# A change to a kernel

A Trainium2 kernel in Tile for eight cores. Each change is traced through the code before it is run; then its result is given, and at the end why.

## The inputs

From the reference program:

~~~python
D_MODEL = 1024
BATCH = 1
SEQ = 512
DEPTH = 1
CHUNK = 64
Q_BLOCK = 128
GLA_HEADS = 4
GLA_DK = 64
GLA_DV = 128
GLA_LOWRANK = 16
GLA_TAU = 16.0
FOX_HEADS = 8
FOX_HD = 64
D_FF = 2816
CONV_W = 3
EPS = 1e-6
GLA_WIDTH = GLA_HEADS * GLA_DV
FOX_WIDTH = FOX_HEADS * FOX_HD
IN_SPLITS = (GLA_HEADS * GLA_DK, GLA_HEADS * GLA_DK, GLA_WIDTH, GLA_WIDTH, GLA_LOWRANK,
             FOX_WIDTH, FOX_WIDTH, FOX_WIDTH, FOX_HEADS, D_MODEL, D_MODEL)
IN_COLS = sum(IN_SPLITS)
IN_OFFSETS = tuple(int(v) for v in np.cumsum(IN_SPLITS)[:-1])
kernel_name = 'hybrid_gla_fox_convffn_block'
_drawn_inputs = setup_float32
def setup_float32(seed: int = 0) -> dict:
    key = jax.random.key(0)
    ks = jax.random.split(key, 20)
    L = DEPTH
    nrm = jax.random.normal
    return {
        'x': nrm(ks[0], (BATCH, SEQ, D_MODEL), jnp.float32),
        'norm_mix_g': 1.0 + 0.02 * nrm(ks[1], (L, D_MODEL), jnp.float32),
        'w_in': nrm(ks[2], (L, D_MODEL, IN_COLS), jnp.float32) * D_MODEL ** -0.5,
        'gla_alpha_w2': nrm(ks[3], (L, GLA_LOWRANK, GLA_HEADS * GLA_DK), jnp.float32) * GLA_LOWRANK ** -0.5,
        'gla_alpha_b': 0.1 * nrm(ks[4], (L, GLA_HEADS * GLA_DK), jnp.float32),
        'gla_out_norm_g': 1.0 + 0.02 * nrm(ks[5], (L, GLA_WIDTH), jnp.float32),
        'fox_forget_b': 3.0 + nrm(ks[6], (L, FOX_HEADS), jnp.float32),
        'fox_q_norm_g': 1.0 + 0.02 * nrm(ks[7], (L, FOX_HD), jnp.float32),
        'fox_k_norm_g': 1.0 + 0.02 * nrm(ks[8], (L, FOX_HD), jnp.float32),
        'gate_b': 0.1 * nrm(ks[9], (L, 2, D_MODEL), jnp.float32),
        'w_gla_branch': nrm(ks[10], (L, GLA_WIDTH, D_MODEL), jnp.float32) * GLA_WIDTH ** -0.5,
        'w_fox_branch': nrm(ks[11], (L, FOX_WIDTH, D_MODEL), jnp.float32) * FOX_WIDTH ** -0.5,
        'w_out': nrm(ks[12], (L, D_MODEL, D_MODEL), jnp.float32) * D_MODEL ** -0.5,
        'norm_ffn_g': 1.0 + 0.02 * nrm(ks[13], (L, D_MODEL), jnp.float32),
        'w_up': nrm(ks[14], (L, D_MODEL, 2 * D_FF), jnp.float32) * D_MODEL ** -0.5,
        'conv_w': nrm(ks[15], (L, CONV_W, D_FF), jnp.float32) * CONV_W ** -0.5,
        'conv_b': 0.02 * nrm(ks[16], (L, D_FF), jnp.float32),
        'w_down': nrm(ks[17], (L, D_FF, D_MODEL), jnp.float32) * D_FF ** -0.5,
        'norm_final_g': 1.0 + 0.02 * nrm(ks[18], (D_MODEL,), jnp.float32),
    }
def setup_float32(seed=0):
    import zlib
    import numpy as np
    out = dict(_drawn_inputs(seed))
    spreads = {}
    factors = {'norm_mix_g': 3.38,
     'gla_alpha_b': 3.805,
     'gla_out_norm_g': 8.0,
     'fox_q_norm_g': 8.0,
     'fox_k_norm_g': 8.0,
     'gate_b': 3.737,
     'norm_ffn_g': 11.284,
     'conv_b': 16.702,
     'norm_final_g': 8.444}
    for name, (base, spread) in spreads.items():
        noise = np.random.default_rng([zlib.crc32(name.encode()), seed]).standard_normal(out[name].shape)
        drawn = base * np.exp(spread * noise) if base else spread * noise
        out[name] = __import__('jax').numpy.asarray(drawn.astype(out[name].dtype))
    for name, factor in factors.items():
        out[name] = (out[name] * factor).astype(out[name].dtype)
    return out
def setup_inputs():
    return {k: jnp.asarray(v).astype(jnp.bfloat16) for k, v in setup_float32(0).items()}
~~~

## The kernel

This version passes the check below.

~~~python
import numpy as np
from concourse import bass, mybir
from concourse.libnrt import CoreAddress, get_dma_mask_from_physical, logical_to_physical_core_id
from concourse.masks import make_identity
FP = mybir.dt.float32
BF = mybir.dt.bfloat16
U8 = mybir.dt.uint8
AF = mybir.ActivationFunctionType
ALU = mybir.AluOpType
ENG = mybir.EngineType
GROUPS = [list(range(8))]
ALL8 = ("core_a", "core_b", "hbm")
PAIRS = ("core_a", "core_b")
EPS = 1e-6
FT = (128, 128, 96)
def input_shard_spec():
    return {
        "x": (None, ALL8, None),
        "gla_alpha_w2": (None, None, PAIRS),
        "gla_alpha_b": (None, PAIRS),
        "gla_out_norm_g": (None, PAIRS),
        "fox_forget_b": (None, ALL8),
        "conv_w": (None, None, ALL8),
        "conv_b": (None, ALL8),
    }
def kernel(tc, ins, outs):
    nc = tc.nc
    out = outs[0]
    act = nc.scalar.activation
    vec = nc.vector
    pool = nc.gpsimd
    mm = nc.tensor.matmul
    ld = nc.sync.dma_start
    la = nc.scalar.dma_start
    with (
        tc.sbuf_pool(name="sb", bufs=1) as sb,
        tc.psum_pool(name="ps", bufs=8) as pp,
        tc.manual_schedule(engines={ENG.PE, ENG.SP, ENG.Pool, ENG.DVE, ENG.Activation}),
    ):
        def T(name, shape, dt=BF):
            return sb.tile(shape, dt, name=name)
        def F32(cols=512, parts=128):
            t = sb.tile([128, 512], FP, name="f32", tag="f32", bufs=11)
            return t[:parts, 0:cols]
        def PS(shape=(128, 512), dt=FP):
            return pp.tile(list(shape), dt, name="bank", tag="bank")
        evx = T("evx", [128, 2, 4, 8, 64])
        evgate = [T(f"evgate{i}", [128, 8, 64]) for i in range(2)]
        evg = T("evg", [128, 8, 64])
        evs = T("evs", [64, 8, 128])
        evf = T("evf", [128, 8, 64])
        evh = T("evh", [128, 4, 8, 2, 64])
        evhg = T("evhg", [128, 8, 512])
        evr = T("evr", [128, 8, 64], FP)
        evu = [T(f"evu{i}", [128, 8, 128]) for i in range(3)]
        fin = T("fin", [128, 8, 518], mybir.dt.uint16)
        outst = T("outst", [128, 4, 2, 512])
        wrm = T("wrm", [128, 512])
        vec.memset(wrm[:], 1.0)
        xsl = T("xsl", [64, 1024])
        ld(out=xsl[:], in_=ins["x"][0])
        nc.scalar.preload_act_table_set("natural_log_exp_and_others")
        cg = T("cg", [8, 128])
        la(out=cg[:], in_=ins["norm_mix_g"].rearrange("o (k p) -> (o k) p", p=128))
        wi = ins["w_in"][0].rearrange("(k p) c -> p k c", p=128)
        wff = T("wff", [128, 8, 81])
        la(out=wff[:, :, 65:81], in_=wi[:, :, 1536:1552])
        ident = T("ident", [128, 128])
        make_identity(nc, ident[:])
        w2d = T("w2d", [17, 64])
        pid = nc.sync.partition_id()
        hp = pid // 2
        def wload(dst, off, n):
            return ld(out=dst, in_=wi[:, :, bass.ds(off, n)])
        col = lambda a: a.rearrange("o p -> p o")
        wgv = T("wgv", [128, 8, 128])
        wgqk = T("wgqk", [128, 8, 128])
        wfqk = T("wfqk", [128, 8, 128])
        wgr = T("wgr", [128, 8, 128])
        wgt = T("wgt", [128, 8, 256])
        c1 = T("c1", [128, 3])
        cgate = T("cgate", [128, 2])
        c2 = T("c2", [12, 128])
        c2a = T("c2a", [8, 128])
        pmask = T("pmask", [128, 3], FP)
        par = np.zeros((2, 128, 3), np.float32)
        par[0, 0:64, 0] = 1.0
        par[1, 64:128, 0] = 1.0
        par[0, :, 1] = 1.0
        par[1, :, 2] = 1.0
        ptab = nc.inline_tensor(par, name="parity")
        wload(wfqk[:, :, 0:64], pid * 64 + 1552, 64)
        wload(wfqk[:, :, 64:128], pid * 64 + 2064, 64)
        wload(wff[:, :, 1:65], pid * 64 + 2576, 64)
        wload(wff[:, :, 0:1], pid + 3088, 1)
        wfb = T("wfb", [128, 4, 1024])
        wgb = T("wgb", [128, 4, 1024])
        wo = T("wo", [128, 8, 1024])
        vec.memset(c2[:], 0.0)
        wu = T("wu", [128, 8, 2, 352])
        def load_rest(first):
            gated(wload(wgqk[:, :, 0:64], hp * 64, 64), first)
            wload(wgqk[:, :, 64:128], hp * 64 + 256, 64)
            wload(wgv[:], hp * 128 + 512, 128)
            ld(out=pmask[:], in_=ptab[bass.ds(pid % 2, 1), :, :].rearrange("o p f -> (o p) f"))
            wload(wgr[:], hp * 128 + 1024, 128)
            ld(out=cgate[:], in_=ins["gate_b"][0].rearrange("g c -> (g c)")[bass.ds(pid * 256, 256)].rearrange("(i p) -> p i", p=128))
            wload(wgt[:], pid * 256 + 3096, 256)
            ld(out=c2a[:], in_=ins["norm_ffn_g"].rearrange("o (k p) -> (o k) p", p=128))
            ld(out=wfb[:], in_=ins["w_fox_branch"][0].rearrange("(k p) c -> p k c", p=128))
            load_wgb(0)
            load_wgb(1)
            load_wo(0, 1)
        def load_wgb(h):
            return ld(out=wgb[:, 2 * h:2 * h + 2], in_=ins["w_gla_branch"][0].rearrange("(k p) c -> p k c", p=128)[:, 2 * h:2 * h + 2])
        def load_c2():
            for i in range(3):
                ld(out=c2[3 * i:3 + 3 * i, :FT[i]], in_=ins["conv_w"][0, :, i * 128:i * 128 + FT[i]])
                ld(out=c2[9 + i:10 + i, :FT[i]], in_=ins["conv_b"][:, i * 128:i * 128 + FT[i]])
        def load_wo(a, n):
            v = slice(a, a + 2 * n - 1, 2)
            return ld(out=wo[:, v], in_=ins["w_out"][0].rearrange("(k p) c -> p k c", p=128)[:, v])
        def load_wu(j, lo=0, hi=352):
            wuv = ins["w_up"][0].rearrange("(k p) c -> p k c", p=128)
            return ld(out=wu[:, :, j, lo:hi], in_=wuv[:, :, bass.ds(pid * 352 + j * 2816 + lo, hi - lo)])
        wd = T("wd", [128, 3, 8, 512])
        wdv = ins["w_down"][0].rearrange("(r f) c -> f r c", r=8)
        gz = T("gz", [128, 512])
        def load_gz():
            ld(out=gz[:], in_=ins["norm_final_g"].rearrange("(o c) -> o c", o=1)[:, bass.ds((pid % 2) * 512, 512)].to_broadcast([128, 512]))
        def gated(i, first):
            tc.add_manual_dep(i.ins, first.ins.name, mybir.DependencyInfo(mybir.DependencyClass.Sync, mybir.DependencyReason.DATA), reason="dma turn")
        def load_wd(i, first=None, rs=slice(0, 8), lo=0, hi=512):
            op = ld(out=wd[:FT[i], i, rs, lo:hi], in_=wdv[i * 128:i * 128 + FT[i], rs, bass.ds((pid % 2) * 512 + lo, hi - lo)])
            if first is not None:
                gated(op, first)
        pc = T("pc", [128, 4], FP)
        vec.memset(pc[:, 0:1], EPS)
        vec.memset(pc[0:64, 1:2], 1.0)
        vec.memset(pc[64:128, 1:2], -1.0)
        vec.memset(pc[0:64, 2:3], float(np.log(0.125)))
        vec.memset(pc[64:128, 2:3], 0.0)
        vec.memset(pc[:, 3:4], -0.5)
        epsc = pc[:, 0:1]
        ones = T("ones", [128, 128])
        vec.memset(ones[:], 1.0)
        blk2 = T("blk2", [128, 128])
        vec.memset(blk2[:], 0.0)
        vec.memset(blk2[0:64, 0:64], 1.0)
        vec.memset(blk2[64:128, 64:128], 1.0)
        zer = T("zer", [128, 128])
        vec.memset(zer[:], 0.0)
        scb = T("scb", [128, 2, 128])
        vec.memset(scb[:], 0.0)
        glrT = T("glrT", [17, 256])
        vec.memset(glrT[:], 1.0)
        gmf = T("gmf", [128, 128])
        pool.affine_select(gmf[:], blk2[:], [[1, 128]], ALU.is_ge, 0.0, base=0, channel_multiplier=-1)
        um = T("um", [128, 128])
        pool.affine_select(um[:], ones[:], [[1, 128]], ALU.is_ge, 0.0, base=0, channel_multiplier=-1)
        tri = T("tri", [128, 128])
        pool.affine_select(tri[:], zer[:], [[-1, 128]], ALU.is_ge, 1e30, base=0, channel_multiplier=1)
        ublk = T("ublk", [128, 128], FP)
        vec.tensor_scalar(ublk[:], gmf[:], -1.0 / 16, None, op0=ALU.mult)
        gm = T("gm", [128, 2, 128], U8)
        vec.tensor_copy(gm[:], gmf[:].unsqueeze(1).to_broadcast([128, 2, 128]))
        sendg = T("sendg", [128, 2, 256])
        pool.memset(sendg[:], 0.0)
        cgf = T("cgf", [128, 8], FP)
        c2f = T("c2f", [128, 12], FP)
        g2f = T("g2f", [128, 8], FP)
        s3 = lambda a: a.rearrange("p (s t) -> p s t", t=64)
        kb = lambda c: c.unsqueeze(2).to_broadcast([128, c.shape[1], 64])
        shared = [evx[:], evgate[0][:], evgate[1][:], evg[:], evs[:], evf[:], evh[:], evr[:], fin[:]] + [e[:] for e in evu]
        with (
            tc.collective(replica_groups=GROUPS, shared_outs=shared, sems=23) as cc,
        ):
            def bcast(i, dst, src, **kw):
                inc = cc.remote_dma_broadcast_einops(dst, src, remote_sem=cc.sems[i], **kw)
                cc.wait_inc(cc.sems[i], inc, acquire=[dst])
            def a2a(i, dst, src):
                bcast(i, dst, src, rearrange="R p S f -> S p R f")
            def ag(i, dst, src):
                bcast(i, dst, src, repeat="R p f -> S p R f")
            wbank = PS()
            def warm(n, cols=512, p=None):
                p = PS() if p is None else p
                for _ in range(n):
                    mm(p[:, 0:cols], lhsT=wrm[:, 0:128], rhs=wrm[:, 0:cols], start=True, stop=True)
            warm(4, p=wbank)
            warm(1, 256, p=wbank)
            pcg = PS([128, 8], BF)
            nc.tensor.transpose(pcg[:], cg[:], ident[0:8, 0:8])
            pxs = PS([128, 8, 64], BF)
            for k in range(8):
                nc.tensor.transpose(pxs[:, k, :], xsl[:, k * 128:(k + 1) * 128], ident[0:64, 0:64])
            warm(1, p=wbank)
            warm(1, 256, p=wbank)
            st = T("st", [64, 4], FP)
            junk = T("junk", [64, 2, 512])
            act(junk[:, 0], xsl[:, 0:512], AF.Square, accum_out=st[:, 0:1])
            vec.tensor_tensor_reduce(junk[:, 1], xsl[:, 512:1024], xsl[:, 512:1024], 1.0 / 1024, EPS, ALU.mult, ALU.add, accum_out=st[:, 1:2])
            vec.tensor_copy(cgf[:], pcg[:])
            act(st[:, 2:3], st[:, 0:1], AF.Ln, bias=st[:, 1:2], scale=1.0 / 1024)
            act(st[:, 3:4], st[:, 2:3], AF.Exp, scale=-0.5)
            la(out=w2d[0:16, :], in_=ins["gla_alpha_w2"][0])
            la(out=w2d[16:17, :], in_=ins["gla_alpha_b"][0:1, :])
            la(out=c1[:, 0:1], in_=ins["fox_forget_b"][0:1, :].to_broadcast([128, 1]))
            la(out=c1[0:64, 1:2], in_=col(ins["fox_q_norm_g"]))
            la(out=c1[64:128, 1:2], in_=col(ins["fox_k_norm_g"]))
            la(out=c1[:, 2:3], in_=col(ins["gla_out_norm_g"]))
            xg = T("xg", [128, 8, 64], FP)
            vec.tensor_tensor(xg[:, 0:4], pxs[:, 0:4], kb(cgf[:, 0:4]), op=ALU.mult)
            dgx = T("dgx", [64, 64])
            vec.tensor_scalar(dgx[:], ident[0:64, 0:64], st[:, 3:4], None, op0=ALU.mult)
            vec.tensor_tensor(xg[:, 4:8], pxs[:, 4:8], kb(cgf[:, 4:8]), op=ALU.mult)
            prs = PS([128, 64])
            mm(prs[:], lhsT=ones[0:64], rhs=dgx[:], start=True, stop=True)
            hs = T("hs", [128, 2, 4, 64])
            for q in range(4):
                h, a = q // 2, 2 * (q % 2)
                hs_op = vec.tensor_tensor(hs[:, h, a:a + 2], xg[:, 2 * q:2 * q + 2], prs[:].unsqueeze(1).to_broadcast([128, 2, 64]), op=ALU.mult)
                bcast((0, 1, 18, 15)[q], evx[:, h, a:a + 2], hs[:, h, a:a + 2], repeat="R p k t -> S p k R t")
            load_rest(hs_op)
            pdv = nc.vector.partition_id()
            half_dve = (pdv % 2) * 256
            res_dve = (pdv % 2) * 2048 + (pdv // 2) * 256
            xs = T("xs", [128, 8, 64])
            vec.tensor_copy(xs[:], pxs[:])
            hk = lambda k: evx[:, k // 4, k % 4].rearrange("p r t -> p (r t)")
            hkt = lambda k, t: hk(k)[:, t * 128:(t + 1) * 128]
            warm(3, p=wbank)
            ppe = nc.tensor.partition_id()
            half_pe = (ppe % 2) * 256
            even_pe = (ppe // 2) * 256
            warm(4, p=wbank)
            hx = lambda k: hk(k)[:, bass.ds(half_pe, 256)]
            hxt = lambda k, t: hk(k)[:, bass.ds(half_pe + t * 128, 128)]
            def part(p, w, c0, ks, half=False, n=128):
                for k in ks:
                    mm(p[:], lhsT=w[:, k, c0:c0 + n], rhs=hx(k) if half else hk(k), start=(k == 0), stop=(k == 7))
            def proj(w, c0=0, half=False):
                p = PS([128, 256 if half else 512])
                part(p, w, c0, range(8), half)
                return p
            c1f = T("c1f", [128, 3], FP)
            vec.tensor_copy(c1f[:], c1[:])
            vec.tensor_scalar(c1f[0:64, 1:2], c1f[0:64, 1:2], -0.125, None, op0=ALU.mult)
            fb, gqk, gout = c1f[:, 0:1], c1f[:, 1:2], c1f[:, 2:3]
            pfqk = PS()
            ptf = PS([128, 4, 81])
            def tmf(ks):
                for k in ks:
                    for t in range(4):
                        mm(ptf[:, t, :], lhsT=hkt(k, t), rhs=wff[:, k, :], start=(k == 0 and t == 0), stop=(k == 7), skip_group_check=True)
            part(pfqk, wfqk, 0, range(0, 2))
            tmf(range(2))
            part(pfqk, wfqk, 0, range(2, 4))
            tmf(range(2, 4))
            part(pfqk, wfqk, 0, range(4, 8))
            fsq = T("fsq", [128, 512])
            act(fsq[:], pfqk[:], AF.Square)
            tmf(range(4, 6))
            pss = PS()
            mm(pss[:], lhsT=blk2[:], rhs=fsq[:], start=True, stop=True)
            tmf(range(6, 8))
            fr = F32()
            act(fr, pss[:], AF.Ln, bias=epsc, scale=1.0 / 64)
            ffc = T("ffc", [128, 4], FP)
            vec.tensor_scalar(ffc[:], ptf[:, :, 0], fb, None, op0=ALU.add)
            glt = T("glt", [128, 4, 16])
            vec.tensor_copy(glt[:], ptf[:, :, 65:81])
            gbf = T("gbf", [128, 2], FP)
            fl = T("fl", [128, 4, 4], FP)
            fh = T("fh", [128, 4])
            flo = T("flo", [128, 4])
            act(fl[:, 0, :], ffc[:], AF.Abs)
            act(fl[:, 1, :], fl[:, 0, :], AF.Exp, scale=-1.0)
            act(fl[:, 2, :], fl[:, 1, :], AF.Ln, bias=1.0)
            act(fr, fr, AF.Exp, scale=-0.5)
            pgqk = PS([128, 256])
            part(pgqk, wgqk, 0, range(2), True)
            pgl = PS([16, 256])
            for t in range(2):
                mm(pgl[:, t * 128:(t + 1) * 128], lhsT=glt[:].rearrange("p t c -> p (t c)")[:, bass.ds((ppe % 2) * 32 + t * 16, 16)], rhs=ident[:], start=True, stop=True)
            vec.tensor_copy(glrT[0:16, :], pgl[:])
            vec.scalar_tensor_tensor(fl[:, 3, :], ffc[:], 0.0, fl[:, 2, :], op0=ALU.min, op1=ALU.subtract)
            vec.tensor_copy(fh[:], fl[:, 3, :])
            vec.tensor_tensor(flo[:], fl[:, 3, :], fh[:], op=ALU.subtract)
            part(pgqk, wgqk, 0, range(2, 6), True)
            pa = PS([128, 128])
            for t in range(2):
                mm(pa[:, t * 64:(t + 1) * 64], lhsT=glrT[:, t * 128:(t + 1) * 128], rhs=w2d[:], start=True, stop=True)
            pcB = PS()
            pof = PS([128, 4])
            hl = (fh, flo)
            for j in range(4):
                for i, f in enumerate(hl):
                    mm(pcB[:, j * 128:(j + 1) * 128], lhsT=f[:, j:j + 1].to_broadcast([128, 128]), rhs=um[:], start=(i == 0), stop=(i == 1))
            n = 0
            for j in range(3):
                for f in hl:
                    mm(pof[:, j + 1:4], lhsT=ones[:], rhs=f[:, j:j + 1].to_broadcast([128, 3 - j]), start=(n == 0), stop=(n == 5), skip_group_check=True)
                    n += 1
            part(pgqk, wgqk, 0, range(6, 8), True)
            qT = T("qT", [64, 512])
            kT = T("kT", [64, 512])
            vec.scalar_tensor_tensor(kT[:], pfqk[64:128, :], gqk[64:128], fr[64:128, :], op0=ALU.mult, op1=ALU.mult)
            ga = F32(128)
            gb = F32(128)
            act(ga, pa[:], AF.Abs)
            vec.tensor_scalar(gb, pa[:], 0.0, None, op0=ALU.min)
            act(ga, ga, AF.Exp, scale=-1.0)
            act(ga, ga, AF.Ln, bias=1.0)
            vec.scalar_tensor_tensor(qT[:], pfqk[0:64, :], gqk[0:64], fr[0:64, :], op0=ALU.mult, op1=ALU.mult)
            nla = T("nla", [128, 2, 2, 64], FP)
            dup = lambda a: a.rearrange("p (t d) -> p t d", d=64).unsqueeze(2).to_broadcast([128, 2, 2, 64])
            pool.tensor_tensor(nla[:], dup(ga), dup(gb), op=ALU.subtract)
            off = T("off", [128, 4], FP)
            act(off[:, 1:4], pof[:, 1:4], AF.Copy)
            cB = F32()
            act(cB[:, 0:128], pcB[:, 0:128], AF.Copy)
            for j in range(1, 4):
                act(cB[:, j * 128:(j + 1) * 128], pcB[:, j * 128:(j + 1) * 128], AF.Identity, bias=off[:, j:j + 1])
            qe = T("qe", [64, 256])
            ke = T("ke", [64, 256])
            gP = T("gP", [64, 4], FP)
            qd = T("qd", [64, 3, 64])
            qP = T("qP", [64, 4, 64])
            q3 = qe[:].rearrange("p (n l) -> p n l", l=64)
            ge = F32(256)
            gd = T("gd", [64, 4], FP)
            ptg = PS([128, 2, 128])
            def gval(ks):
                for k in ks:
                    for t in range(2):
                        mm(ptg[:, t, :], lhsT=hxt(k, t), rhs=wgv[:, k, :], start=(k == 0 and t == 0), stop=(k == 7), skip_group_check=True)
            tmg = T("tmg", [128, 2, 128])
            fv = T("fv", [128, 4, 64])
            vd = T("vd", [128, 4, 2, 64])
            sendgt = [T(f"sendgt{i}", [128, 8, 64]) for i in range(2)]
            def sigmoid(i, p, e, c):
                act(e[:, c], p[:], AF.Exp, scale=-1.0, bias=gbf[:, i:i + 1])
                yield
                act(e[:, c], e[:, c], AF.Ln, bias=1.0)
                yield
                yield act(sendgt[i][:].rearrange("p s t -> p (s t)")[:, c], e[:, c], AF.Exp, scale=-1.0)
            lg = [F32((t + 1) * 128) for t in range(4)]
            pm = [T(f"pm{t}", [128, (t + 1) * 128]) for t in range(4)]
            pT = [T(f"pT{t}", [128, t + 1, 128]) for t in range(4)]
            dg = [T(f"dg{t}", [128, 128]) for t in range(4)]
            fs = [T(f"fs{t}", [128, 4], FP) for t in range(4)]
            sp = [None] * 4
            def qk(t):
                w = (t + 1) * 128
                sp[t] = PS([128, w])
                mm(sp[t][:], lhsT=qT[:, t * 128:w], rhs=kT[:, 0:w], start=True, stop=False, skip_group_check=True)
                mm(sp[t][:, t * 128:w], lhsT=ident[:], rhs=tri[:], start=False, stop=True, skip_group_check=True)
            def logit(t):
                w = (t + 1) * 128
                vec.tensor_tensor_reduce(lg[t], sp[t][:], cB[:, 0:w], 1.0, 3e38, ALU.add, ALU.min, accum_out=fs[t][:, 0:1])
            def expo(t):
                act(pm[t][:], lg[t], AF.Exp, scale=-1.0, bias=fs[t][:, 0:1], accum_out=fs[t][:, 2:3])
            def diag(t, e=vec):
                vec.reciprocal(fs[t][:, 3:4], fs[t][:, 2:3])
                e.tensor_scalar(dg[t][:], ident[:], fs[t][:, 3:4], None, op0=ALU.mult)
            def ptrans(t, cp=None):
                q = PS([128, t + 1, 128])
                for j in range(t + 1):
                    mm(q[:, j, :], lhsT=pm[t][:, j * 128:(j + 1) * 128], rhs=dg[t][:], start=True, stop=True)
                if cp is None:
                    act(pT[t][:], q[:], AF.Copy)
                else:
                    vec.tensor_copy(pT[t][:], q[:])
            def pv(t):
                w = (t + 1) * 128
                for j in range(t + 1):
                    mm(poT[:, t * 128:w], lhsT=vd[:, j].rearrange("p a d -> p (a d)"), rhs=pT[t][:, j, :], start=(j == 0), stop=(j == t), skip_group_check=True)
            gv = lambda t, lo=0, hi=128: tmg[lo:hi, t, :]
            act(fv[:], ptf[:, :, 1:65], AF.Copy)
            pool.tensor_copy(vd[:], fv[:].unsqueeze(2).to_broadcast([128, 4, 2, 64]))
            gval(range(4))
            qk(3)
            logit(3)
            pcu = PS([128, 256])
            for t in range(2):
                mm(pcu[:, t * 128:(t + 1) * 128], lhsT=nla[:, t].rearrange("p e d -> p (e d)"), rhs=ublk[:],
                   start=True, stop=True)
            act(ge, pcu[:], AF.Exp, scale=pc[:, 1:2], bias=pc[:, 2:3])
            act(gd[:], pcu[0:64, :].rearrange("p (n l) -> p n l", l=64)[:, :, 63], AF.Exp)
            expo(3)
            qk(2)
            logit(2)
            gval(range(4, 8))
            act(tmg[:], ptg[:], AF.Copy)
            expo(2)
            qk(1)
            vec.tensor_tensor(ke[:], pgqk[64:128, :], ge[64:128, :], op=ALU.mult)
            pgr = PS([128, 256])
            part(pgr, wgr, 0, range(3), True)
            logit(1)
            expo(1)
            diag(3)
            vec.tensor_tensor(qe[:], pgqk[0:64, :], ge[0:64, :], op=ALU.mult)
            pool.tensor_copy(gP[:, 0:1], pmask[0:64, 2:3])
            for n in range(3):
                pool.tensor_tensor(gP[:, n + 1:n + 2], gP[:, n:n + 1], gd[:, n:n + 1], op=ALU.mult)
            pool.tensor_tensor(qP[:], q3, gP[:].unsqueeze(2).to_broadcast([64, 4, 64]), op=ALU.mult)
            pool.tensor_tensor(qd[:], q3[:, 1:4], gd[:, 0:3].unsqueeze(2).to_broadcast([64, 3, 64]), op=ALU.mult)
            pkd = PS([128, 2, 64], BF)
            for t in range(2):
                nc.tensor.transpose(pkd[:, t, :], ke[:, t * 128:(t + 1) * 128], ident[0:64, 0:64])
            qk(0)
            part(pgr, wgr, 0, range(3, 6), True)
            ket = T("ket", [128, 2, 64])
            vec.tensor_copy(ket[:], pkd[:])
            logit(0)
            diag(2)
            diag(1)
            ptrans(3)
            expo(0)
            part(pgr, wgr, 0, range(6, 8), True)
            pkv = [PS([64, 2, 128]), PS([64, 2, 128])]
            for n in range(4):
                b = (n % 2) * 64
                mm(pkv[n % 2][:, n // 2, :], lhsT=ket[b:b + 64, n // 2, :], rhs=gv(n // 2, b, b + 64), start=True, stop=True)
            psc = PS([128, 2, 128])
            for t in range(2):
                mm(psc[:, t, :], lhsT=ke[:, t * 128:(t + 1) * 128], rhs=qe[:, t * 128:(t + 1) * 128], start=True, stop=True)
            R = F32(512, 64).rearrange("p (n d) -> p n d", n=4)
            Rb = T("Rb", [64, 3, 128])
            sfin = T("sfin", [64, 128])
            def rstep(n):
                vec.scalar_tensor_tensor(R[:, n + 1, :], R[:, n, :], gd[:, n:n + 1], pkv[(n + 1) % 2][:, (n + 1) // 2, :], op0=ALU.mult, op1=ALU.add)
            vec.tensor_copy(R[:, 0, :], pkv[0][:, 0, :])
            rstep(0)
            rstep(1)
            ptrans(2)
            pgt0 = PS()
            part(pgt0, wgt, 0, range(2))
            diag(0)
            rstep(2)
            sfin_op = vec.tensor_scalar(sfin[:], R[:, 3, :], gd[:, 3:4], None, op0=ALU.mult)
            ag(10, evs[:], sfin[:])
            gated(load_wo(2, 1), sfin_op)
            load_wo(4, 2)
            load_wo(1, 1)
            pool.tensor_copy(Rb[:], R[:, 0:3, :])
            ptrans(1)
            poT = PS()
            pv(3)
            part(pgt0, wgt, 0, range(2, 3))
            ptrans(0, vec)
            pv(2)
            pv(1)
            vec.copy_predicated(scb[:], gm[:], psc[:])
            part(pgt0, wgt, 0, range(3, 4))
            pv(0)
            sl = F32(256)
            act(sl, pgr[:], AF.Exp, scale=-1.0)
            act(sl, sl, AF.Ln, bias=1.0)
            act(sl, sl, AF.Exp, scale=-1.0)
            sendf = T("sendf", [128, 512])
            sendf_op = vec.tensor_scalar(sendf[:], poT[:], pmask[:, 0:1], None, op0=ALU.mult)
            a2a(2, evf[:], s3(sendf[:]))
            vec.tensor_scalar(gbf[:], cgate[:], -1.0, None, op0=ALU.mult)
            part(pgt0, wgt, 0, range(4, 8))
            g0 = sigmoid(0, pgt0, F32(), slice(0, 512))
            next(g0)
            pog = PS([128, 256])
            for t in range(2):
                mm(pog[:, t * 128:(t + 1) * 128], lhsT=gv(t), rhs=scb[:, t, :], start=(t == 0), stop=False, skip_group_check=True)
            for n in range(1, 4):
                mm(pog[:, n * 64:(n + 1) * 64], lhsT=Rb[:, n - 1, :], rhs=qd[:, n - 1, :], start=False, stop=False, skip_group_check=True)
            vec.scalar_tensor_tensor(sl, pgr[:], gout, sl, op0=ALU.mult, op1=ALU.mult)
            mm(pog[:], lhsT=evs[:].rearrange("p r d -> p (r d)")[:, bass.ds(even_pe, 128)], rhs=qP[:].rearrange("p n l -> p (n l)"),
               start=False, stop=True, skip_group_check=True)
            gsq = T("gsq", [128, 256])
            act(gsq[:], pog[:], AF.Square)
            vec.tensor_tensor(sl, pog[:], sl, op=ALU.mult)
            pgt1 = [PS([128, 256]), PS([128, 256])]
            def pgate(h, ks):
                for k in ks:
                    mm(pgt1[h][:], lhsT=wgt[:, k, 128:256], rhs=hk(k)[:, h * 256:(h + 1) * 256], start=(k == 0), stop=(k == 7))
            pgate(0, range(4))
            pgs = PS([128, 256])
            mm(pgs[:], lhsT=ones[:], rhs=gsq[:], start=True, stop=True)
            pgate(0, range(4, 8))
            pgate(1, range(8))
            next(g0)
            grs = F32(256)
            act(grs, pgs[:], AF.Ln, bias=epsc, scale=1.0 / 128)
            act(grs, grs, AF.Exp, scale=-0.5)
            sendg_op = vec.tensor_tensor(sendg[:].rearrange("p a t -> p (a t)")[:, bass.ds(half_dve, 256)], sl, grs, op=ALU.mult)
            a2a(4, evg[:], sendg[:].rearrange("p a (s t) -> p (a s) t", t=64))
            gated(load_wo(3, 2), sendg_op)
            next(g0)
            a2a(3, evgate[0][:], sendgt[0][:])
            e1 = F32()
            g1 = [sigmoid(1, pgt1[h], e1, slice(h * 256, (h + 1) * 256)) for h in range(2)]
            for _ in range(3):
                for g in g1:
                    gate_op = next(g)
            a2a(19, evgate[1][:], sendgt[1][:])
            gated(load_wo(7, 1), gate_op)
            load_wu(0, 0, 256)
            load_c2()
            of = T("of", [128, 4, 64])
            vec.tensor_tensor(of[:], evf[:, 0::2, :], evf[:, 1::2, :], op=ALU.add)
            og = T("og", [128, 4, 64])
            og_op = vec.tensor_tensor(og[:], evg[:, 0::2, :], evg[:, 1::2, :], op=ALU.add)
            psf = PS([128, 8, 64])
            for m in range(8):
                for j in range(4):
                    mm(psf[:, m, :], lhsT=wfb[:, j, m * 128:(m + 1) * 128], rhs=of[:, j, :], start=(j == 0), stop=(j == 3))
            y = T("y", [128, 2, 4, 64])
            yf = [T(f"yf{h}", [128, 4, 64])[:] for h in range(2)]
            yg = [T(f"yg{h}", [128, 4, 64])[:] for h in range(2)]
            warm(1)
            psg = [PS([128, 4, 64]), PS([128, 4, 64])]
            for h in range(2):
                for m in range(4):
                    for j in range(4):
                        mm(psg[h][:, m, :], lhsT=wgb[:, j, (2 * m + h) * 128:(2 * m + h + 1) * 128], rhs=og[:, j, :], start=(j == 0), stop=(j == 3))
            psc1 = F32(256).rearrange("p (k t) -> p k t", t=64)
            act(psc1, psf[:, 1::2], AF.Copy)
            pool.tensor_tensor(yf[1], psc1, evgate[1][:, 4:8], op=ALU.mult)
            vec.tensor_tensor(yf[0], psf[:, 0::2], evgate[0][:, 4:8], op=ALU.mult)
            for h in range(2):
                vec.tensor_tensor(yg[h], psg[h][:], evgate[h][:, 0:4], op=ALU.mult)
                vec.tensor_tensor(y[:, h], yf[h], yg[h], op=ALU.add)
            warm(1)
            px = [PS([128, 2, 64]) for _ in range(4)]
            order = [(k, m) for k in range(0, 8, 2) for m in range(8)] + [(k, m) for q in range(4) for k in range(1, 8, 2) for m in (2 * q, 2 * q + 1)]
            for k, m in order:
                mm(px[m // 2][:, m % 2, :], lhsT=wo[:, k, m * 128:(m + 1) * 128], rhs=y[:, k % 2, k // 2, :],
                   start=(k == 0 and m % 2 == 0), stop=(k == 7), skip_group_check=True)
            xq = T("xq", [128, 8, 64])
            xb = T("xb", [128, 8, 64])
            for q in range(4):
                qs = slice(2 * q, 2 * q + 2)
                vec.tensor_tensor(xb[:, qs], px[q][:], xs[:, qs], op=ALU.add)
                ag((5, 9, 11, 14)[q], evh[:, q].rearrange("p r k t -> p r (k t)"), xb[:, qs].rearrange("p k t -> p (k t)"))
            pg2 = PS([128, 8], BF)
            nc.tensor.transpose(pg2[:], c2a[:], ident[0:8, 0:8])
            vec.tensor_copy(g2f[:], pg2[:])
            pxq = PS([128, 64])
            for h in range(2):
                act(xq[:, 4 * h:4 * h + 4], xb[:, 4 * h:4 * h + 4], AF.Square)
                for k in range(4 * h, 4 * h + 4):
                    mm(pxq[:], lhsT=ones[:], rhs=xq[:, k, :], start=(k == 0), stop=(k == 7))
            xr = T("xr", [128, 64], FP)
            act(xr[:], pxq[:], AF.Ln, bias=epsc, scale=1.0 / 1024)
            last_exp = act(xr[:], xr[:], AF.Exp, scale=-0.5)
            ag(12, evr[:], xr[:])
            gated(load_wu(0, 256, 352), last_exp)
            load_wu(1)
            load_wd(0)
            load_wd(1, rs=slice(0, 4))
            load_gz()
            rall = evr[:].rearrange("p r t -> p (r t)")
            nc.scalar.preload_act_table_set("gelu_apprx_tanh_and_others")
            pc2 = PS([128, 12], BF)
            nc.tensor.transpose(pc2[:], c2[:], ident[0:12, 0:12])
            vec.tensor_copy(c2f[:], pc2[:])
            warm(2)
            for k in range(8):
                vec.tensor_scalar(evhg[:, k].rearrange("p (r t) -> p r t", t=64), evh[:, k // 2, :, k % 2, :], g2f[:, k:k + 1], None, op0=ALU.mult)
            pu = {}
            def up(i, j, ks=range(8)):
                F = FT[i]
                if ks[0] == 0:
                    pu[i, j] = PS([F, 512])
                p = pu[i, j]
                for k in ks:
                    mm(p[:], lhsT=wu[:, k, j, i * 128:i * 128 + F], rhs=evhg[:, k], start=(k == 0), stop=(k == 7))
                return p[:]
            cs = [F32(512, F) for F in FT]
            ars = [F32(512, F) for F in FT]
            w = lambda i, j: c2f[:FT[i], 3 * i + j:1 + 3 * i + j]
            def scale(i, a):
                F = FT[i]
                vec.tensor_tensor(ars[i], a, rall[:F], op=ALU.mult)
                act(cs[i], ars[i], AF.Identity, scale=w(i, 2), bias=c2f[:F, 9 + i:10 + i])
            def conv(i):
                c, ar = cs[i], ars[i]
                vec.scalar_tensor_tensor(c[:, 1:], ar[:, 0:511], w(i, 1), c[:, 1:], op0=ALU.mult, op1=ALU.add)
                vec.scalar_tensor_tensor(c[:, 2:], ar[:, 0:510], w(i, 0), c[:, 2:], op0=ALU.mult, op1=ALU.add)
                act(c, c, AF.Gelu_apprx_tanh)
                pool.tensor_tensor(c, c, rall[:FT[i]], op=ALU.mult)
            def emit(i, v):
                F = FT[i]
                u = T(f"u{i}", [F, 4, 2, 128])
                q = lambda a: a.rearrange("p (a t) -> p a t", a=4)
                vec.tensor_tensor(u[:, :, 0, :], q(cs[i]), q(v), op=ALU.mult)
                op = vec.tensor_copy(u[:, :, 1, :], u[:, :, 0, :])
                a2a(6 + i, evu[i][:F], u[:].rearrange("p a b t -> p (a b) t"))
                if i == 0:
                    load_wd(1, op, rs=slice(4, 8))
                elif i == 1:
                    load_wd(2, op, hi=256)
                else:
                    load_wd(2, op, lo=256)
            for ks in (range(2), range(2, 4)):
                for i in range(2):
                    up(i, 0, ks)
            a0 = up(0, 0, range(4, 8))
            a1 = up(1, 0, range(4, 8))
            a2 = up(2, 0)
            scale(0, a0)
            scale(1, a1)
            conv(0)
            v0 = up(0, 1)
            v1 = up(1, 1)
            conv(1)
            scale(2, a2)
            resT = T("resT", [128, 4, 2, 64])
            for q in range(2):
                vec.tensor_copy(resT[:, 2 * q:2 * q + 2].rearrange("p k a t -> p a k t"),
                                evh[:].rearrange("p q r k t -> p (q r k t)")[:, bass.ds(res_dve + q * 1024, 256)].rearrange("p (a k t) -> p a k t", a=2, k=2))
            emit(0, v0)
            conv(2)
            emit(1, v1)
            emit(2, up(2, 1))
            nc.scalar.preload_act_table_set("natural_log_exp_and_others")
            SL = (slice(0, 256), slice(256, 384), slice(384, 512))
            pd = [PS([128, 256]), PS([128, 128]), PS([128, 128])]
            def down(i, c):
                F = FT[i]
                for r in range(8):
                    mm(pd[c][:], lhsT=evu[i][:F, r, :], rhs=wd[:F, i, r, SL[c]], start=(i == 0 and r == 0), stop=(i == 2 and r == 7), skip_group_check=True)
            for i, c in ((0, 0), (0, 1), (0, 2), (1, 0), (2, 0), (1, 1), (2, 1), (1, 2), (2, 2)):
                down(i, c)
                if (i, c) == (0, 2):
                    for k in range(4):
                        c = max(0, k - 1)
                        o = (k % 2) * 128 if c == 0 else 0
                        mm(pd[c][:, o:o + 128], lhsT=resT[:, k].rearrange("p a t -> p (a t)"), rhs=ident[:],
                           start=False, stop=False, skip_group_check=True)
            zj = T("zj", [128, 512])
            zr = T("zr", [128, 8], FP)
            fz = lambda r, c: fin[:, r, c].bitcast(BF)
            def zsq(c):
                act(zj[:, SL[c]], pd[c][:], AF.Square, scale=1.0 / 32, accum_out=fin[:, 0, 512 + 2 * c:514 + 2 * c].bitcast(FP))
            def zout(c):
                vec.tensor_tensor(fz(0, SL[c]), pd[c][:], gz[:, SL[c]], op=ALU.mult)
            zout(0)
            zsq(0)
            zout(1)
            zsq(1)
            zsq(2)
            zout(2)
            view = out[0].rearrange("(g p) f -> g p f", p=128)
            turns = ((1,), (2, 3), (4, 5, 6, 7))
            phys = lambda arm, r: logical_to_physical_core_id(arm.logical - arm.logical % 8 + r, arm.node_id_4)
            for arm in tc.SwitchCoreId([ENG.Pool, ENG.SP, ENG.Activation, ENG.DVE], n=128):
                rank = arm.logical % 8
                if rank:
                    dst = CoreAddress.from_physical(phys(arm, 0))
                    turn = 0 if rank == 1 else 1 + rank // 4
                    for part_ in (slice(0, 256), slice(256, 384), slice(512, 518), slice(384, 512)):
                        sem = (20, 21, 22)[turn] if part_.start == 384 else (13, 16, 17)[turn]
                        cc.remote_dma(fin[:, rank, part_], fin[:, 0, part_], remote_sem=cc.sems[sem], pid=dst.pnc, routing_id=dst.rid,
                                      dma_engine_mask=get_dma_mask_from_physical(arm.pa.phys, phys(arm, 0)))
                else:
                    def inc(b, parts):
                        return sum(parts * 2 * bin(get_dma_mask_from_physical(phys(arm, r), arm.pa.phys)).count("1") // 2 for r in turns[b])
                    def late(b):
                        cc.wait_inc(cc.sems[(20, 21, 22)[b]], inc(b, 1), acquire=[fin[:, r, 384:512] for r in turns[b]])
                    def take(b):
                        cc.wait_inc(cc.sems[(13, 16, 17)[b]], inc(b, 3), acquire=[fin[:, r, a] for r in turns[b] for a in (slice(0, 384), slice(512, 518))])
                        g, n = ((0, 1), (1, 1), (2, 2))[b]
                        bs = slice(g, g + n)
                        vec.tensor_reduce(zr[:, bs], fin[:, 2 * g:2 * g + 2 * n, 512:518].bitcast(FP).rearrange("p (g r) c -> p g r c", g=n), axis=mybir.AxisListType.XY, op=ALU.add)
                        vec.tensor_scalar(zr[:, bs], zr[:, bs], EPS, None, op0=ALU.add)
                        pool.tensor_tensor(zr[:, 4 + g:4 + g + n], zr[:, bs], pc[:, 3:4].to_broadcast([128, n]), op=ALU.pow)
                    def give(g, h=slice(0, 2)):
                        vec.tensor_scalar(outst[:, g, h], fz(slice(2 * g + h.start, 2 * g + h.stop), slice(0, 512)), zr[:, 4 + g:5 + g], None, op0=ALU.mult)
                        ld(out=view[g][:, h.start * 512:h.stop * 512], in_=outst[:, g, h].rearrange("p h f -> p (h f)"))
                    take(0)
                    take(1)
                    give(0, slice(0, 1))
                    late(0)
                    give(0, slice(1, 2))
                    take(2)
                    late(1)
                    give(1)
                    late(2)
                    give(2)
                    give(3)
~~~

## The check

Each version is built for the chip and then run in the instruction-level simulator with its race detector on. The run must end, and the outputs must be finite and agree with the reference within bounds. A version can fail by a data race, a semaphore race, a deadlock, NaN or inf, wrong values, a read of memory that it has not written, or a refusal by the build. The simulator fills memory that was never written with NaN and refuses most reads of bytes that still belong to an earlier tile. Tile gives a tile its slot at its first write; tiles of one tag take their slots in the order in which the code first writes them, while other ready work may be reordered; a deadlock over slots is found when the kernel is built.

## Change 1, to the kernel above

~~~diff
--- before.py
+++ after.py
@@ -673,7 +673,7 @@
                         bs = slice(g, g + n)
                         vec.tensor_reduce(zr[:, bs], fin[:, 2 * g:2 * g + 2 * n, 512:518].bitcast(FP).rearrange("p (g r) c -> p g r c", g=n), axis=mybir.AxisListType.XY, op=ALU.add)
                         vec.tensor_scalar(zr[:, bs], zr[:, bs], EPS, None, op0=ALU.add)
-                        pool.tensor_tensor(zr[:, 4 + g:4 + g + n], zr[:, bs], pc[:, 3:4].to_broadcast([128, n]), op=ALU.pow)
+                        pool.tensor_tensor(zr[:, 4 + g:4 + g + n], zr[:, bs], pc[:, 3:4].to_broadcast([128, n]), op=ALU.divide)
                     def give(g, h=slice(0, 2)):
                         vec.tensor_scalar(outst[:, g, h], fz(slice(2 * g + h.start, 2 * g + h.stop), slice(0, 512)), zr[:, 4 + g:5 + g], None, op0=ALU.mult)
                         ld(out=view[g][:, h.start * 512:h.stop * 512], in_=outst[:, g, h].rearrange("p h f -> p (h f)"))
~~~

### Trace

1. The diff has one hunk, inside `take(b)` on the rank-0 arm. The Pool instruction that writes `zr[:, 4 + g:4 + g + n]` from `zr[:, bs]` and `pc[:, 3:4].to_broadcast([128, n])` changes `op=ALU.pow` to `op=ALU.divide`. Buffers touched: `zr` [128, 8] fp32 and `pc` [128, 4] fp32, both SBUF. No semaphore, tag, PSUM bank, shape or index changes.

2. Operands by trip. `take(0)`: `g, n = (0, 1)`, so `zr[:, 0:1]` is read and `zr[:, 4:5]` written. `take(1)`: `(1, 1)`, so `zr[:, 1:2]` is read and `zr[:, 5:6]` written. `take(2)`: `(2, 2)`, so `zr[:, 2:4]` is read and `zr[:, 6:8]` written. All lie within 8 columns. `pc` column 3 is written by `vec.memset(pc[:, 3:4], -0.5)` on all 128 partitions before any read. Are all bytes written? Yes: `vec.tensor_reduce(zr[:, bs], ...)` and the add of `EPS` fill `zr[:, bs]`.

3. Could the ordering change? The instruction reads and writes the same access patterns on the same engine. The producer `vec.tensor_scalar(zr[:, bs], ...)` and the consumer `zr[:, 4 + g:5 + g]` in `give` stay cross-engine dependencies that Tile orders with semaphores. No race and no wait cycle is added.

4. Is the operand placement legal? GpSimd cannot reach PSUM, as the Trainium skill's GPSIMD page states; both inputs and the output are in SBUF, so that rule holds. The Trainium skill does not say whether GpSimd's two-tensor form accepts `divide`. It does show VectorE with divide ALU operations in its own reciprocal, which says nothing of Pool. No printed line uses `divide` on any engine, so a refusal remains possible but is not shown.

5. What value was needed? `zsq(c)` accumulates `Square` with `scale=1.0 / 32`, so each partial is the sum of z²/1024 over its columns. For `take(0)` the reduce covers `fin[:, 0:2, 512:518]` viewed as fp32: two ranks times three partial sums. Ranks 2g and 2g+1 hold the two 512-column halves, since `wd` is loaded at `(pid % 2) * 512`. The total is therefore the mean square over 1024 columns, and adding `EPS` gives m. The final RMS normalisation needs m to the power -0.5, which is what `pow` with exponent -0.5 gives.

6. What does the new instruction give? In0 is m and in1 is -0.5, so the result is m / (-0.5) = -2m. For m = 1 the old factor is 1 and the new one is -2; for m = 4 the old factor is 0.5 and the new one is -8. If the operands were taken in the reverse order, the result would be -0.5/m, still negative: -0.5 at m = 1. Is there any m for which either form equals m^-0.5? m is a sum of squares plus 1e-6, hence positive, and m^-0.5 is positive; both forms are negative, so never.

7. Does a later line undo this? `give` computes `outst[:, g, h]` as `fz(...)` times `zr[:, 4 + g:5 + g]` and then stores it with `ld(out=view[g]...)`. There is no second scaling, square root or sign flip. `zout` multiplied by `gz` only, before the scaling. Each row group g = 0..3 uses columns 4 to 7, all written by the changed line, so all 512 output rows get the wrong sign and magnitude.

8. Could NaN or inf appear first? The divisor is the constant -0.5, which is not zero. m is finite, since the unchanged kernel gives finite output from the same sums. -2m times a bf16 z times gain stays far from overflow: z is a residual sum with a feed-forward term, and even a mean square in the thousands gives products well below bf16's range, which is that of fp32. In the reversed order the divisor is m, at least 1e-6, so that is finite too.

9. Could the check's bounds hide the error? The correct output has a root mean square of about the gain `norm_final_g`, which is scaled by 8.444, so values are around 8. A sign flip alone makes a relative error of 2, before the magnitude error. No sensible bound admits that.

10. Weighing. Wrong values follow on every schedule once the kernel builds, because the row scale is -2m in place of m^-0.5. The one competitor is a build refusal of `divide` on Pool, for which no printed line or rule speaks. Ordering, space, initialisation and semaphores are untouched. The forecast is a run that ends with finite outputs that have the wrong sign and scale.

Verdict before the run: it gives wrong values (chance of passing: 1 in 100).

### Result

The version was refused by the build.

~~~text
AssertionError: tensor_tensor on nc.gpsimd: divide with in0 dt.float32, in1 dt.float32 and out dt.float32 has no Pool-engine datapath: with a floating-point out the Pool engine runs only pow, or add, subtract and mult on floating-point inputs (neuron-cc: NCC_IBIR766 "the Pool engine only supports pow/add/subtract/mult for float TensorTensor", or NCC_IXCG966 / NCC_IXCG083 when in0 is a 32- or 64-bit integer); use nc.vector.tensor_tensor
~~~

## Why change 1 failed

Another version passed the same check. Against the failing version:

~~~diff
--- before.py
+++ after.py
@@ -140,7 +140,6 @@
         vec.memset(pc[64:128, 1:2], -1.0)
         vec.memset(pc[0:64, 2:3], float(np.log(0.125)))
         vec.memset(pc[64:128, 2:3], 0.0)
-        vec.memset(pc[:, 3:4], -0.5)
         epsc = pc[:, 0:1]
         ones = T("ones", [128, 128])
         vec.memset(ones[:], 1.0)
@@ -622,7 +621,7 @@
             conv(2)
             emit(1, v1)
             emit(2, up(2, 1))
-            nc.scalar.preload_act_table_set("natural_log_exp_and_others")
+            nc.scalar.preload_act_table_set("abs_reciprocal_sqrt_and_small")
             SL = (slice(0, 256), slice(256, 384), slice(384, 512))
             pd = [PS([128, 256]), PS([128, 128]), PS([128, 128])]
             def down(i, c):
@@ -641,7 +640,7 @@
             zr = T("zr", [128, 8], FP)
             fz = lambda r, c: fin[:, r, c].bitcast(BF)
             def zsq(c):
-                act(zj[:, SL[c]], pd[c][:], AF.Square, scale=1.0 / 32, accum_out=fin[:, 0, 512 + 2 * c:514 + 2 * c].bitcast(FP))
+                act(zj[:, SL[c]], pd[c][:], AF.Square, accum_out=fin[:, 0, 512 + 2 * c:514 + 2 * c].bitcast(FP))
             def zout(c):
                 vec.tensor_tensor(fz(0, SL[c]), pd[c][:], gz[:, SL[c]], op=ALU.mult)
             zout(0)
@@ -672,8 +671,7 @@
                         g, n = ((0, 1), (1, 1), (2, 2))[b]
                         bs = slice(g, g + n)
                         vec.tensor_reduce(zr[:, bs], fin[:, 2 * g:2 * g + 2 * n, 512:518].bitcast(FP).rearrange("p (g r) c -> p g r c", g=n), axis=mybir.AxisListType.XY, op=ALU.add)
-                        vec.tensor_scalar(zr[:, bs], zr[:, bs], EPS, None, op0=ALU.add)
-                        pool.tensor_tensor(zr[:, 4 + g:4 + g + n], zr[:, bs], pc[:, 3:4].to_broadcast([128, n]), op=ALU.divide)
+                        act(zr[:, 4 + g:4 + g + n], zr[:, bs], AF.Abs_reciprocal_sqrt, bias=epsc, scale=1.0 / 1024)
                     def give(g, h=slice(0, 2)):
                         vec.tensor_scalar(outst[:, g, h], fz(slice(2 * g + h.start, 2 * g + h.stop), slice(0, 512)), zr[:, 4 + g:5 + g], None, op0=ALU.mult)
                         ld(out=view[g][:, h.start * 512:h.stop * 512], in_=outst[:, g, h].rearrange("p h f -> p (h f)"))
~~~

The cause is the single changed token in `pool.tensor_tensor(zr[:, 4 + g:4 + g + n], zr[:, bs], pc[:, 3:4].to_broadcast([128, n]), op=ALU.divide)`. `zr` and `pc` are both declared with `FP`, so in0, in1 and out are fp32, which is the triple the message prints.

The deciding rule comes from the message. With a floating-point out, Pool's `tensor_tensor` runs only `pow`, or `add`, `subtract` and `mult` on floating-point inputs; `divide` has no datapath there. The assertion fires while the instruction is built, so no value is computed.

The passing kernel has the same line with `ALU.pow`, which is on that list. Its other Pool `tensor_tensor` calls use `ALU.subtract` and `ALU.mult`, also listed.

The repair cures the fault: it replaces the Pool instruction by `act(zr[:, 4 + g:4 + g + n], zr[:, bs], AF.Abs_reciprocal_sqrt, bias=epsc, scale=1.0 / 1024)`. The factor 1/1024 formerly came from squaring `scale=1.0 / 32` in `zsq`, which now has no scale. The `EPS` add moves into `bias=epsc`, so the row factor is again (mean square + EPS)^-0.5. The preload names `"abs_reciprocal_sqrt_and_small"` instead of the set with exp and ln.

On a chip. The build refuses this version, so no program exists and nothing reaches a chip.

The trace in hindsight. Step 4 left the deciding question open. It wrote that "The Trainium skill does not say whether GpSimd's two-tensor form accepts `divide`" and that a refusal "remains possible but is not shown". Step 10 then ranked the arithmetic first on the unchecked condition "once the kernel builds". Its forecast of "a run that ends with finite outputs" was false, as was the verdict of wrong values: the build refused the instruction and nothing ran.

A build refusal precedes every value, so the operator's legality on Pool had to be weighed first. The printed code held all that the rule needs: engine `pool`, form `tensor_tensor`, `op=ALU.divide`, and fp32 for `zr` and `pc`. Every Pool `tensor_tensor` in the passing kernel uses only `subtract`, `mult` or `pow`; that is a warning, not a proof, and the list itself is in the message.

The arithmetic of steps 5 to 9 is sound: m / (-0.5) is -2m, negative for every row. That fault was real in the code but is not run. The passing version does not have it, because it restores the inverse square root.

To carry over. When a change swaps the ALU operator of a Pool `tensor_tensor`, check operator and dtypes against what that engine runs before working out values: with floating-point output, the message allows `pow`, or `add`, `subtract` and `mult` on floating-point inputs, and no `divide`.
